# A change to a kernel

A Trainium2 kernel in raw Bass. Each change is traced through the code before it is run; then its result is given, and at the end why.

## The inputs

From the reference program:

~~~python
D_MODEL = 1024
BATCH = 1
SEQ = 256
DEPTH = 1
CHUNK = 64
D_MIX = 2 * D_MODEL
SSD_WIDTH = D_MIX // 2
SSD_HEAD_DIM = 64
SSD_HEADS = SSD_WIDTH // SSD_HEAD_DIM
SSD_GROUPS = 2
SSD_HPG = SSD_HEADS // SSD_GROUPS
SSD_STATE = 128
SSD_CONV = 4
SSD_CONV_CH = SSD_WIDTH + 2 * SSD_GROUPS * SSD_STATE
SC_WIDTH = D_MIX - SSD_WIDTH
SC_GROUP_DIM = 64
SC_GROUPS = SC_WIDTH // SC_GROUP_DIM
SC_CONV = 3
IN_COLS = SSD_WIDTH + SSD_CONV_CH + SSD_HEADS + 3 * SC_WIDTH
N_EXPERT_GROUPS = 4
EXPERTS_PER_GROUP = 8
N_EXPERTS = N_EXPERT_GROUPS * EXPERTS_PER_GROUP
TOP_K_IN_GROUP = 2
D_FF_EXPERT = D_MODEL // 2
EXPERT_BLOCK = 128
EPS = 1e-6
D_MIX_2 = D_MODEL
D_LRU = D_MIX_2 // 2
LRU_BLOCKS = 8
LRU_BLOCK = D_LRU // LRU_BLOCKS
CONV_WIDTH = 4
LRU_C = 8.0
GLA_HEADS = 4
GLA_DV = (D_MIX_2 - D_LRU) // GLA_HEADS
GLA_DK = GLA_DV // 2
GLA_K = GLA_HEADS * GLA_DK
GLA_V = GLA_HEADS * GLA_DV
GATE_RANK = 16
GATE_TAU = 16.0
D_FF = ((8 * D_MODEL // 3 + 255) // 256) * 256
def setup_inputs(seed=0):
    out = dict(first_inputs(seed))
    for name, value in second_inputs(seed + 1).items():
        if name != "x":
            out[name + "_2"] = value
    return out
def setup_inputs(seed=0):
    import zlib
    import numpy as np
    out = dict(_drawn_inputs(seed))
    spreads = {}
    factors = {'norm1_2': 2.931,
     'lru_ba_2': 42.729,
     'lru_bi_2': 33.63,
     'gla_b_alpha_2': 8.0,
     'gla_norm_2': 6.733,
     'norm2_2': 4.272,
     'final_norm_2': 7.755,
     'conv_b_2': 4.27}
    for name, (base, spread) in spreads.items():
        noise = np.random.default_rng([zlib.crc32(name.encode()), seed]).standard_normal(out[name].shape)
        drawn = base * np.exp(spread * noise) if base else spread * noise
        out[name] = __import__('jax').numpy.asarray(drawn.astype(out[name].dtype))
    for name, factor in factors.items():
        out[name] = (out[name] * factor).astype(out[name].dtype)
    return out
~~~

## The kernel

This version passes the check below. Parts that the changes do not touch are left out, as marked.

~~~python
from contextlib import ExitStack
import numpy as np
import concourse.bass as bass
from concourse import mybir
F32 = mybir.dt.float32
F32R = mybir.dt.float32r
I32 = mybir.dt.int32
ALU = mybir.AluOpType
ACT = mybir.ActivationFunctionType
AX_X = mybir.AxisListType.X
P = 128
T = 256
TB = T // P
D = 1024
KC = D // P
EPS = 1e-6
# ... lines 17 to 19 left out
XC = XBC // P
# ... lines 21 to 23 left out
NG, EPG, NE, FF = 4, 8, 32, 512
CAP = 32
ROUND = NE * CAP
# ... lines 27 to 34 left out
SLOTS = 6
# ... lines 36 to 47 left out
def bcast(ap, shape):
    return ap.broadcast_to(shape)
# ... lines 50 to 52 left out
def build(nc, ctx, x, w, out, stop=9):
    def sb(name, shape, dt=F32, where=ctx):
        return where.enter_context(nc.sbuf_tensor(name, shape, dt))
    def sem(name):
        return ctx.enter_context(nc.semaphore(name))
# ... lines 58 to 64 left out
    res = sb("res", [P, TB, D])
    ident = sb("ident", [P, P])
    m_le = sb("m_le", [P, P])
    m_gt = sb("m_gt", [P, P])
    ones = sb("ones", [P, P])
    blk64 = sb("blk64", [P, P])
    iota_f = sb("iota_f", [P, P])
    iota_p = sb("iota_p", [P, 1])
# ... lines 73 to 78 left out
    w_rt = sb("w_rt", [P, KC, NG + NE])
    w_al = sb("w_al", [RANK + 1, 256])
    sm = sb("sm", [P, 96])
    rounds_i = sb("rounds_i", [1, 2], I32)
    sp4 = sb("sp4", [P, 8, LC])
    bank = [ctx.enter_context(nc.psum_tensor(f"bank{i}", [P, 512], F32)) for i in range(8)]
    ph = ExitStack()
# ... lines 86 to 96 left out
    adt = sb("adt", [P, 8, TB, HEADS], where=ph)
    ef = sb("ef", [P, 2, HEADS], where=ph)
# ... lines 99 to 126 stand in the diff
    k_tok = sb("k_tok", [P, TB, 256], where=ph)
    v_tok = sb("v_tok", [P, TB, 512], where=ph)
# ... lines 129 to 134 left out
    gnorm = sb("gnorm", [P, P], where=ph)
# ... lines 136 to 142 left out
    def cols_unit(wt, *spans):
        u = len(units)
        parts, at = [], 0
        for c0, n in spans:
            dst = whole(u).rearrange("p (k n) -> p k n", k=KC)[:, :, at:at + n]
# ... lines 148 to 153 left out
        dst = whole(u)[:, 0:n * D].rearrange("p (k n) -> p k n", k=n)
        src = wt[chunk * P:(chunk + n) * P, :].rearrange("(k p) n -> p k n", p=P)
# ... lines 156 to 184 left out
    UA, GA = len(units), len(grans)
# ... lines 186 to 196 left out
    G_FF = len(grans)
# ... lines 198 to 213 left out
    GEND = len(grans)
    assert (UA, GA) == (15, 60) and sorted(GO) == list(range(FC)), sorted(GO)
    ld_x = sem("ld_x")
    ld_par = sem("ld_par")
    landed = [sem(f"landed{s}") for s in range(SLOTS)]
# ... lines 219 to 224 stand in the diff
    act_chain = sem("act_chain")
    pool_chain = sem("pool_chain")
    par_turned = sem("par_turned")
    par_ready = sem("par_ready")
    ss_act = sem("ss_act")
    ms_ready = sem("ms_ready")
    rstd_ready = sem("rstd_ready")
    nrm_dve = sem("nrm_dve")
    nrm_act = sem("nrm_act")
# ... lines 234 to 281 left out
    res_mix = sem("res_mix")
    stored = sem("stored")
    ld_fgain = sem("ld_fgain")
    lt_ready = sem("lt_ready")
    tok_turned = sem("tok_turned")
    tok_act = sem("tok_act")
    tok_dve = sem("tok_dve")
# ... lines 289 to 296 stand in the diff
    xt_kept = sem("xt_kept")
    gu_raw = sem("gu_raw")
# ... lines 299 to 306 left out
    moe_added = sem("moe_added")
    res_moe = sem("res_moe")
    res_mid = sem("res_mid")
    lam_ready = sem("lam_ready")
    c_const = sem("c_const")
    c_mask = sem("c_mask")
    ld_c = sem("ld_c")
# ... lines 314 to 350 left out
    res_mix2 = sem("res_mix2")
# ... lines 352 to 355 left out
    res_ffn = sem("res_ffn")
# ... lines 357 to 360 left out
    neg_half = sm[:, 8:24]
    N_ROWS_A = sum(tile == 0 for _, tile, _, _ in PROWS)
    N_SMALL = len(PROWS) + 3 + 2 + 1 + NG + 2
    def counter(semaphore):
        n = [0]
        def link(eng, ins):
            n[0] += 1
            ins.then_inc(semaphore, 1)
# ... lines 369 to 376 stand in the diff
        link_dve(dve, nc.vector.tensor_tensor_reduce(
            out=dst[:, 1, :], in0=src[:, 1, :], in1=src[:, 1, :], scale=1.0, scalar=0.0,
            op0=ALU.mult, op1=ALU.add, accum_out=sm[:, 1:2]))
        dve.wait_ge(ss_act, n + 1)
        nc.vector.tensor_scalar(sm[:, 2:4], sm[:, 0:2], 1.0 / D, EPS, ALU.mult, ALU.add).then_inc(ms_ready, 1)
        dve.wait_ge(rstd_ready, n + 1)
        nc.vector.tensor_scalar(dst[:, 0, :], src[:, 0, :], sm[:, 4:5], None, ALU.mult).then_inc(nrm_dve, 1)
    def norm_pool(pool, n):
        pool.wait_ge(ms_ready, n + 1)
        nc.gpsimd.tensor_tensor(sm[:, 4:6], sm[:, 2:4], neg_half[:, 0:2], ALU.pow).then_inc(rstd_ready, 1)
    def turn_pe(pe, n, t, src):
        pe.wait_ge(nrm_act, n + 1)
        pe.wait_ge(nrm_dve, n + 1)
        for c in range(KC):
            if t == 0 and TURN_BANK[c] == 4:
                pe.wait_ge(par_ready, 1)
            for b in range(TB):
                mm = nc.tensor.transpose(bank[TURN_BANK[c]][:, b * P:(b + 1) * P], src[:, b, c * P:(c + 1) * P], ident[:, :])
            mm.then_inc(turned, 1)
# ... lines 396 to 438 left out
    def turn_gran(pe, g, dst, a, t=None):
# ... lines 440 to 448 left out
    def flow_gran(pe, g, dsts, a, k0):
# ... lines 450 to 458 left out
        mm.then_inc(gran_used, 1)
# ... lines 460 to 465 left out
    def row_gran(pe, g, banks, a_chunk, first, last, free=None):
        pe.wait_ge(split_lo, g + 1)
        pe.wait_ge(split_hi, g + 1)
        for b in range(TB):
            for half in range(2):
                if free is not None:
                    pe.wait_ge(free[0], free[1] + 2 * b + half)
                for i, (wt, x_part) in enumerate(PASSES):
# ... lines 474 to 486 stand in the diff
        link_pool(pool, nc.gpsimd.tensor_tensor(u2, u, u, ALU.mult))
# ... lines 488 to 512 left out
        for name, tile, row, n in PROWS:
# ... lines 514 to 532 left out
    def _(sp):
        sp.dma_start(res[:, :, :], x.rearrange("(b p) d -> p b d", p=P)).then_inc(ld_x, 16)
        sp.wait_ge(ld_par, 16 * N_ROWS_A)
        for u in range(UA):
# ... lines 537 to 541 left out
            if u < 2:
                sp.wait_ge(*unit_landed(u))
            if u == 1:
                load_small(sp)
        if stop == 1:
            sp.wait_ge(res_mix, 1)
            sp.dma_start(out.rearrange("(b p) d -> p b d", p=P), res[:, :, :]).then_inc(stored, 16)
            sp.wait_ge(stored, 16)
            return
        def load_expert(x, e, of_pair, free):
            s = E_SLOT[of_pair]
            for n, name in enumerate(("w_gate", "w_up", "w_down")):
                if free is not None and n != 1:
                    sp.wait_ge(gu_raw if n == 0 else ye_raw, free)
# ... lines 556 to 558 left out
        for i in range(2):
            for s in range(3):
                u = max(u for u in range(UA) if u % SLOTS == E_SLOT[i] + s)
# ... lines 562 to 567 stand in the diff
        sp.wait_ge(routed, 1)
        n_rounds = sp.value_load(rounds_i[0:1, 0:1], min_val=1, max_val=T // CAP)
        with sp.If(n_rounds > 1):
# ... lines 571 to 574 left out
        if stop in (2, 3):
            sp.wait_ge(res_moe if stop == 2 else res_mid, 1)
            sp.dma_start(out.rearrange("(b p) d -> p b d", p=P), res[:, :, :]).then_inc(stored, 16)
            sp.wait_ge(stored, 16)
            return
        before_last = sp.value_load(rounds_i[0:1, 1:2], min_val=NE - 1, max_val=NE * T // CAP - 1)
        for u in range(UA, len(units)):
            s = u % SLOTS
            if u < UA + SLOTS:
                sp.wait_ge(ye_raw if s % 3 == 2 else gu_raw, before_last if s >= 3 else before_last + 1)
            else:
                sp.wait_ge(split_hi, last_gran[u - SLOTS] + 1)
# ... lines 587 to 592 stand in the diff
            sp.wait_ge(stored, 16)
            return
        for b in range(TB):
            sp.wait_ge(out_ready, b + 1)
            sp.dma_start(out[b * P:(b + 1) * P, :], nrm[:, b, :]).then_inc(stored, 16)
        sp.wait_ge(stored, 16 * TB)
    @block.gpsimd
    def _(pool):
        def mask(tile, op, step, mult, base=0):
# ... lines 602 to 694 left out
        log1p_pool(pool, sp4[:, 2, :], sp4[:, 3, :], sp4[:, 4, :], sp4[:, 5, :], sp4[:, 6, :])
# ... lines 696 to 721 stand in the diff
        act.wait_ge(ld_x, 16)
        norm_act(act, 0, res, xdt)
        act.wait_ge(par_turned, 1)
        nc.scalar.activation(par[:, 0:ROWS_A], bank[4][:, 0:ROWS_A], ACT.Copy).then_inc(par_ready, 1)
        act.wait_ge(par_ready, 1)
        turn_act(act, 0, "norm_mix")
        def copy_xbc(i):
            act.wait_ge(gran_used, i + 1)
# ... lines 730 to 734 left out
            nc.scalar.activation(cv[:, i % 3, :], bank[i % 4][:, 0:T], ACT.Copy,
                                 scale=pcol("ssd_conv_w", 3 * XC + i)).then_inc(xbc_copied, 1)
        def silu_xbc(i):
            act.wait_ge(conv_done, i + 1)
            dst = cv[:, i % 3, :] if i < KC else bc_t[:, i - KC, :]
            nc.scalar.activation(dst, cv[:, i % 3, :], ACT.Silu, bias=pcol("ssd_conv_b", i)).then_inc(silu_done, 1)
        def keep_x(i):
            act.wait_ge(x_turned, i + 1)
            src = bank[4 + i % 2][:, 0:T].rearrange("p (b c) -> p b c", b=TB)
# ... lines 744 to 837 left out
                    hi_ssd(n + 2 * (g == G_WO + 3))
# ... lines 839 to 846 stand in the diff
                                 scale=pcol("norm_ffn", c)).then_inc(tok_act, 1)
        act.wait_ge(margin, 1)
        nc.scalar.activation(r8[:, 5, :, 0:NG], r8[:, 4, :, 0:NG], ACT.Exp).then_inc(exp_ready, 1)
        act.wait_ge(margin, 2)
        nc.scalar.activation(r1[:, 5, :], r1[:, 4, :], ACT.Exp).then_inc(exp_ready, 1)
        act.wait_ge(routed, 1)
        n_rounds = act.value_load(rounds_i[0:1, 0:1], min_val=1, max_val=T // CAP)
        def expert_act(x, e):
# ... lines 855 to 857 left out
            nc.scalar.activation(h_t[:, :], bank[4][:, 0:P], ACT.Copy).then_inc(ht_kept, 1)
            act.wait_ge(ye_raw, x + 1)
            for j in range(2):
                ins = nc.scalar.activation(y_e[CAP * e:CAP * (e + 1), 256 * j:256 * (j + 1)],
                                           bank[2][CAP * j:CAP * (j + 1), 0:256], ACT.Copy)
            ins.then_inc(ye_act, 1)
        with act.Fori(0, n_rounds) as r:
# ... lines 865 to 882 stand in the diff
        turn_act(act, 1, "norm1_2")
# ... lines 884 to 890 left out
        for g in range(GA + 2, G_FF):
            hi(act, g)
            if g == GA + 2:
                act.wait_ge(c_mask, 1)
                act.wait_ge(z_raw, 1)
                nc.scalar.activation(z_t[0:RANK, :], bank[7][0:RANK, 0:T], ACT.Copy).then_inc(zt_kept, 1)
            if GA + 2 <= g < GA + 6:
                c = g - GA - 2
                act.wait_ge(gran_used, GA + c + 1)
                nc.scalar.activation(lpad[:, c, 3:T + 3], bank[c][:, 0:T], ACT.Copy).then_inc(lx_copied, 1)
# ... lines 901 to 945 left out
            if G_LG + 2 <= g < G_LG + 6:
                c = g - G_LG - 2
                act.wait_ge(gran_used, G_LG + c + 1)
                nc.scalar.activation(lgate[:, c, :], bank[c][:, 0:T], ACT.Gelu_apprx_tanh).then_inc(lgate_kept, 1)
            if g == G_LG + 3:
                act.wait_ge(o_raw, 1)
                act.wait_ge(upd_raw, 1)
                for n in range(2):
                    nc.scalar.activation(v_tok[:, n, :], bank[4 + n][:, :], ACT.Square).then_inc(o_sq, 1)
            if G_LG + 4 <= g < G_LG + 8:
                c = g - G_LG - 4
                act.wait_ge(lru_prod, c + 1)
                nc.scalar.activation(act_q[:, 0, c, :], nrm[:, 1, c * T:(c + 1) * T], ACT.Copy).then_inc(lru_hi, 1)
            if g == G_WO2 + 4:
                for b in range(TB):
                    act.wait_ge(gla_turned, b + 1)
                    nc.scalar.activation(act_q[:, 0, 4:8, b * P:(b + 1) * P],
                                         bank[6 + b][:, :].rearrange("p (c t) -> p c t", c=4), ACT.Copy)\
# ... lines 964 to 975 stand in the diff
            hi(act, g)
            for f in range(FC):
                if g == GU[f] + 2:
                    act.wait_ge(gran_used, GU[f] + 1)
# ... lines 980 to 982 left out
                if g == GU[f] + 3:
                    act.wait_ge(f_prod, f + 1)
                    if f >= 8:
# ... lines 986 to 992 stand in the diff
        dve.wait_ge(const_ready, 1)
        link_dve(dve, nc.vector.memset(sm[:, 24:25], EPS))
        norm_dve(dve, 0, res, xdt)
# ... lines 996 to 1010 left out
        def conv_xbc(i):
            dve.wait_ge(xbc_copied, i + 1)
            for tap in range(3):
                ins = nc.vector.scalar_tensor_tensor(out=cv[:, i % 3, :], in0=pad[:, i % 3, tap:tap + T],
# ... lines 1015 to 1104 left out
        for g in range(GA):
# ... lines 1106 to 1136 left out
            for h in range(2):
                for n in range(2 * h, 2 * h + 2):
                    if g == (G_SC + 21, G_WO)[h]:
                        norm_y(n)
                    if g == (G_SC + 22, G_WO + 1)[h]:
# ... lines 1142 to 1152 stand in the diff
            nc.vector.tensor_scalar(tok_t[:, c, :], bank[c % 4][:, 0:T], pcol("norm_ffn", c), None,
                                    ALU.mult).then_inc(tok_dve, 1)
        def by_token(v, n):
            return bcast(v.unsqueeze(2), [P, TB, n])
        def first_max(v, top, n, eq, at, best, hot):
            link_dve(dve, nc.vector.tensor_reduce(top, v, AX_X, ALU.max))
            link_dve(dve, nc.vector.tensor_tensor(eq, v, by_token(top, n), ALU.is_equal))
            link_dve(dve, nc.vector.scalar_tensor_tensor(
                out=at, in0=eq, scalar=-100.0, in1=bcast(iota_f[:, 0:n].unsqueeze(1), [P, TB, n]),
                op0=ALU.mult, op1=ALU.add))
# ... lines 1163 to 1172 stand in the diff
        def by_group(v):
            return v.rearrange("p b (g e) -> p b g e", g=NG)
        def over_experts(v):
# ... lines 1176 to 1182 stand in the diff
        first_max(r8[:, 6, :, :], r1[:, 2, :], EPG, r8[:, 2, :, :], r8[:, 3, :, :], r1[:, 7, :], r8[:, 7, :, :])
        link_dve(dve, nc.vector.scalar_tensor_tensor(out=r8[:, 8, :, :], in0=r8[:, 7, :, :], scalar=-3e38,
                                                     in1=r8[:, 6, :, :], op0=ALU.mult, op1=ALU.add))
        first_max(r8[:, 8, :, :], r1[:, 3, :], EPG, r8[:, 2, :, :], r8[:, 3, :, :], r1[:, 7, :], r8[:, 9, :, :])
        nc.vector.tensor_tensor(r1[:, 4, :], r1[:, 3, :], r1[:, 2, :], ALU.subtract).then_inc(margin, 1)
# ... lines 1188 to 1190 left out
        nc.vector.tensor_tensor(rt[:, 4, :, :], rt[:, 2, :, :], rt[:, 3, :, :], ALU.add).then_inc(member, 1)
# ... lines 1192 to 1194 left out
        link_dve(dve, nc.vector.tensor_scalar(r1[:, 6, :], r1[:, 5, :], 1.0, None, ALU.add))
        link_dve(dve, nc.vector.tensor_tensor(r1[:, 6, :], r1[:, 6, :], r1[:, 1, :], ALU.mult))
# ... lines 1197 to 1253 stand in the diff
                for s in range(2):
                    k = 8 * r + 2 * i + s
                    for half in range(2):
                        dve.wait_ge(xt_raw, 2 * k + half + 1)
                        nc.vector.tensor_tensor(
                            x_t[:, s, 4 * half:4 * half + 4, :],
# ... lines 1260 to 1266 stand in the diff
                        dve.wait_ge(gate_silu, x + 1)
                        nc.vector.tensor_tensor(h_e[:, :], h_e[:, :], bank[0][:, P:2 * P], ALU.mult)\
                          .then_inc(h_ready, 1)
                        dve.wait_ge(ye_raw, x + 1)
                        for j in range(2, 4):
                            ins = nc.vector.tensor_copy(y_e[CAP * e:CAP * (e + 1), 256 * j:256 * (j + 1)],
                                                        bank[2][CAP * j:CAP * (j + 1), 0:256])
# ... lines 1274 to 1298 stand in the diff
        for g in range(GA, GA + 2):
            lo(dve, g)
# ... lines 1301 to 1304 left out
        def conv_lru(c):
            dve.wait_ge(lx_copied, c + 1)
            dve.wait_ge(c_mask, 1)
            for tap in range(4):
                wc = pcol("conv_w_2", tap * LC + c)
                src = lpad[:, c, tap:tap + T]
# ... lines 1311 to 1314 left out
                ins = nc.vector.scalar_tensor_tensor(out=lx[:, c, :], in0=src, scalar=wc, in1=lx[:, c, :],
# ... lines 1316 to 1319 left out
        for g in range(GA + 2, G_FF):
# ... lines 1321 to 1379 left out
            if g == G_LG + 4:
# ... lines 1381 to 1387 left out
                for n in range(2):
                    v = v_tok[:, n, :].rearrange("p (c d) -> p c d", c=4)
                    gv = g_tok[:, :, :].rearrange("p b (c q d) -> p q (b c) d", c=2, q=2)[:, n]
                    ins = nc.vector.tensor_tensor(v, v, gv, ALU.mult)
                ins.then_inc(gla_ready, 1)
# ... lines 1393 to 1401 left out
            if g == G_WO2 + 4:
                for b in range(TB):
                    dve.wait_ge(gla_hi, b + 1)
                    nc.vector.tensor_tensor(act_q[:, 1, 4:8, b * P:(b + 1) * P],
# ... lines 1406 to 1415 stand in the diff
            lo(dve, g)
        turn_dve(dve, 2, "norm2_2")
        for g in range(G_FF + 2, GEND):
            lo(dve, g)
            for f in range(FC):
# ... lines 1421 to 1423 left out
                                            ALU.mult).then_inc(f_prod, 1)
                if g == GU[f] + 3:
# ... lines 1426 to 1438 stand in the diff
        pe.wait_ge(ld_par, 16 * N_ROWS_A)
# ... lines 1440 to 1564 left out
        for g in range(G_WO, GA):
# ... lines 1566 to 1576 left out
            row_gran(pe, g, bank[0:4], a, g == G_WO, g == GA - 1, (b_used, 5) if g == G_WO else None)
            if g < G_WO + 3:
# ... lines 1579 to 1602 stand in the diff
        nc.tensor.matmul(bank[5][:, 0:NE], m_lt[:, :], rt[:, 4, 0, :], start=True, stop=True)
        for o, last in ((NE, m_lt), (2 * NE, ones)):
# ... lines 1605 to 1621 stand in the diff
                                o = (4 * half + c) * P
                                mm = nc.tensor.matmul(bank[5 + half][:, c * P:(c + 1) * P], tok[:, b, o:o + P],
# ... lines 1624 to 1629 stand in the diff
                        turn = 16 * r + 4 * i + 2 * s + e // 2 + 1
# ... lines 1631 to 1641 left out
                        nc.tensor.transpose(bank[4][:, 0:P], h_e[:, :], ident[:, :]).then_inc(ht_raw, 1)
# ... lines 1643 to 1653 left out
                                                      start=(c == 0), stop=(c == FF // P - 1))
# ... lines 1655 to 1660 stand in the diff
                        nc.tensor.matmul(bank[M_BANK[q]][:, :], gmat[:, s, b * P:(b + 1) * P],
                                         y_e[:, half * 512:(half + 1) * 512], start=True, stop=True)\
# ... lines 1663 to 1670 stand in the diff
        def lru_gates(c):
            pe.wait_ge(lx_ready, c + 1)
            if c == 0:
                pe.wait_ge(ld_c, 16 * 5)
# ... lines 1675 to 1748 left out
        for g in range(G_WO2, G_FF):
# ... lines 1750 to 1755 left out
            if c == 2:
                pe.wait_ge(gla_ready, 1)
                for b in range(TB):
                    for h in range(4):
                        o = (2 * b + h // 2) * P
                        mm = nc.tensor.transpose(bank[6 + b][:, h * P:(h + 1) * P], v_tok[:, h % 2, o:o + P],
                                                 ident[:, :])
# ... lines 1763 to 1770 stand in the diff
        out_of = {g: f for f, g in GO.items()}
        for g in range(G_FF, GEND):
# ... lines 1773 to 1799 left out
~~~

## The check

Each version is built for the chip and then run in the instruction-level simulator with its race detector on. The run must end, and the outputs must be finite and agree with the reference within bounds. A version can fail by a data race, a semaphore race, a deadlock, NaN or inf, wrong values, a read of memory that it has not written, or a refusal by the build. The simulator fills memory that was never written with NaN and refuses most reads of bytes that still belong to an earlier tile.

## Change 1, to the kernel above

~~~diff
--- before.py
+++ after.py
@@ -99,28 +99,28 @@
     ph.close()
     ph = ExitStack()
     tok = sb("tok", [P, TB, D], where=ph)
-    moe = sb("moe", [P, TB, D], where=ph)
     x_t = sb("x_t", [P, 2, KC, P], where=ph)
     tok_t = x_t[:, :, :, :].rearrange("p a c t -> p (a c t)").rearrange("p (c t) -> p c t", c=KC)
     y_e = sb("y_e", [P, D], where=ph)
     fgain = sb("fgain", [P, D], where=ph)
     onehot = sb("onehot", [P, 2, TB, P], where=ph)
+    gated = sb("gated", [P, 2, TB, P], where=ph)
+    gtmp = sb("gtmp", [P, TB, P], where=ph)
     gmat = sb("gmat", [P, 2, T], where=ph)
-    gtmp = sb("gtmp", [P, 2, T], where=ph)
     h_e = sb("h_e", [P, P], where=ph)
     h_t = sb("h_t", [P, P], where=ph)
-    rows = sb("rows", [P, 4, T], where=ph)
     pos = sb("pos", [P, TB, 4], where=ph)
-    diag = y_e[:, :].rearrange("p (b k j) -> p b k j", b=TB, j=P)
-    rt = moe[:, 0, 0:12 * TB * NE].rearrange("p (n b e) -> p n b e", n=12, b=TB)
-    r8 = moe[:, 1, 0:16 * TB * EPG].rearrange("p (n b e) -> p n b e", n=16, b=TB)
-    r1 = moe[:, 1, 256:256 + 16 * TB].rearrange("p (n b) -> p n b", b=TB)
+    lgt = sb("lgt", [P, TB, NG + NE], where=ph)
+    rt = sb("rt", [P, 12, TB, NE], where=ph)
+    r8 = sb("r8", [P, 10, TB, EPG], where=ph)
+    r1 = sb("r1", [P, 16, TB], where=ph)
+    rank_i = sb("rank_i", [P, TB * NE + 1], I32, where=ph)
     m_lt = sb("m_lt", [P, P], where=ph)
     ph.close()
     ph = ExitStack()
-    nrm = sb("nrm", [P, TB, D], where=ph)
     lpad = sb("lpad", [P, LC, T + 3], where=ph)
     lx = sb("lx", [P, LC, T], where=ph)
+    nrm = sb("nrm", [P, TB, D], where=ph)
     lgate = sb("lgate", [P, LC, T], where=ph)
     lr = nrm[:, 0, :].rearrange("p (c t) -> p c t", c=LC)
     lru_w = sb("lru_w", [P, 2, LC, P], where=ph)
@@ -219,6 +219,7 @@
     const_ready = sem("const_ready")
     split_hi = sem("split_hi")
     split_lo = sem("split_lo")
+    bank_done = sem("bank_done")
     gran_used = sem("gran_used")
     landed_c = [sem(f"landed_c{s}") for s in range(SLOTS)]
     dve_chain = sem("dve_chain")
@@ -289,8 +290,8 @@
     logits_raw = sem("logits_raw")
     member = sem("member")
     rank_raw = sem("rank_raw")
-    diag_ready = sem("diag_ready")
-    rows_raw = sem("rows_raw")
+    gmat_raw = sem("gmat_raw")
+    gmat_kept = sem("gmat_kept")
     routed = sem("routed")
     built = sem("built")
     xt_raw = sem("xt_raw")
@@ -369,8 +370,10 @@
             eng.wait_ge(semaphore, n[0])
         return link
     link_dve, link_act, link_pool = counter(dve_chain), counter(act_chain), counter(pool_chain)
-    def norm_act(act, n, src, dst):
+    def norm_act(act, n, src, dst, block_1=None):
         nc.scalar.activation(dst[:, 0, :], src[:, 0, :], ACT.Square, accum_out=sm[:, 0:1]).then_inc(ss_act, 1)
+        if block_1 is not None:
+            act.wait_ge(*block_1)
         act.wait_ge(rstd_ready, n + 1)
         nc.scalar.activation(dst[:, 1, :], src[:, 1, :], ACT.Copy, scale=sm[:, 5:6]).then_inc(nrm_act, 1)
     def norm_dve(dve, n, src, dst):
@@ -474,13 +477,19 @@
                     mm = nc.tensor.matmul(banks[2 * b + half][:, :], a_chunk[:, x_part, b * P:(b + 1) * P],
                                           wt[:, g % 2, half * 512:(half + 1) * 512],
                                           start=(first and i == 0), stop=(last and i == 2))
+                if last and 2 * b + half < 3:
+                    mm.then_inc(bank_done, 1)
         mm.then_inc(gran_used, 1)
-    def add_res(dve, banks, done):
+    def add_res(dve, n, g, banks, done):
         for b in range(TB):
             for half in range(2):
                 r = res[:, b, half * 512:(half + 1) * 512]
+                if 2 * b + half < 3:
+                    dve.wait_ge(bank_done, 3 * n + 2 * b + half + 1)
+                else:
+                    dve.wait_ge(gran_used, g + 1)
                 ins = nc.vector.tensor_tensor(r, r, banks[2 * b + half][:, :], ALU.add)
-        ins.then_inc(done, 1)
+            ins.then_inc(done, 1)
     def small(i, n):
         return adt[:, i, :, :]
     def log1p_pool(pool, u, u2, q, dst, add):
@@ -562,6 +571,8 @@
                 sp.wait_ge(split_hi, last_gran[u] + 1)
                 sp.wait_ge(split_lo, last_gran[u] + 1)
             load_expert(i, i, i, None)
+        sp.wait_ge(res_mix, 2)
+        sp.dma_start(fgain[:, :], w["final_norm"].partition_broadcast(P)).then_inc(ld_fgain, 16)
         with sp.Fori(1, NE // 2) as j:
             for i in range(2):
                 load_expert(2 * j + i, 2 * j + i, i, 2 * j + i - 1)
@@ -587,6 +598,14 @@
                 sp.wait_ge(split_lo, last_gran[u - SLOTS] + 1)
             for dst, src in units[u]:
                 sp.dma_start(dst, src).then_inc(landed_c[s], 16)
+            if u == UA + SLOTS - 1:
+                sp.wait_ge(c_const, 1)
+                for n, name in enumerate(("lru_wa_2", "lru_wi_2")):
+                    for q in range(2):
+                        lo_, hi_ = 64 * q, 64 * q + 64
+                        sp.dma_start(lru_w[lo_:hi_, n, :, lo_:hi_],
+                                     w[name].rearrange("(c q) i j -> q i c j", q=2)[q]).then_inc(ld_c, 16)
+                sp.dma_start(gnorm[:, :], w["gla_norm_2"].partition_broadcast(P)).then_inc(ld_c, 16)
         if stop == 4:
             sp.wait_ge(res_mix2, 1)
             sp.dma_start(out.rearrange("(b p) d -> p b d", p=P), res[:, :, :]).then_inc(stored, 16)
@@ -696,26 +715,25 @@
         nc.gpsimd.tensor_scalar(sp4[:, 7, :], sp4[:, 5, :], -4.0, None, ALU.mult).then_inc(lam_ready, 1)
         if stop == 1:
             return
-        pool.wait_ge(res_mix, 1)
+        pool.wait_ge(res_mix, 2)
         link_pool(pool, nc.gpsimd.memset(m_lt[:, :], 1.0))
         nc.gpsimd.affine_select(out=m_lt[:, :], in_=m_lt[:, :], compare_op=ALU.is_gt, fill=0.0, base=0,
                                 pattern=[[1, P]], channel_multiplier=-1).then_inc(lt_ready, 1)
         norm_pool(pool, 1)
-        norm_pool(pool, 2)
+        pool.wait_ge(ms_ready, 3)
+        nc.gpsimd.tensor_tensor(sm[:, 80:84], sm[:, 76:80], neg_half[:, 0:4], ALU.pow).then_inc(rstd_ready, 1)
         if stop <= 3:
             return
         pool.wait_ge(res_mid, 1)
         nc.gpsimd.memset(lru_w[:, :, :, :], 0.0).then_inc(c_const, 1)
-        norm_pool(pool, 3)
         link_pool(pool, nc.gpsimd.memset(lpad[:, :, 0:3], 0.0))
         link_pool(pool, nc.gpsimd.memset(z_t[:, :], 1.0))
         link_pool(pool, nc.gpsimd.tensor_tensor(m_gtc[:, :], m_gt[:, :], blk64[:, :], ALU.mult))
         nc.gpsimd.memset(sm[:, 64:65], 1.0).then_inc(c_mask, 1)
         pool.wait_ge(o_ms, 1)
         nc.gpsimd.tensor_tensor(sm[:, 56:64], sm[:, 48:56], neg_half[:, 0:8], ALU.pow).then_inc(o_rstd, 1)
+        norm_pool(pool, 3)
         norm_pool(pool, 4)
-        if stop >= 5:
-            norm_pool(pool, 5)
     @block.scalar
     def _(act):
         load_rows(act, 0)
@@ -839,8 +857,7 @@
         if stop == 1:
             return
         act.wait_ge(res_mix, 1)
-        act.dma_start(fgain[:, :], w["final_norm"].partition_broadcast(P)).then_inc(ld_fgain, 16)
-        norm_act(act, 1, res, tok)
+        norm_act(act, 1, res, tok, (res_mix, 2))
         for c in range(0, KC, 2):
             act.wait_ge(tok_turned, c + 1)
             nc.scalar.activation(tok_t[:, c, :], bank[c % 4][:, 0:T], ACT.Copy,
@@ -865,18 +882,16 @@
             with act.Fori(0, NE // 4) as k:
                 for e in range(4):
                     expert_act(NE * r + 4 * k + e, e)
+        act.wait_ge(moe_added, NE * n_rounds + 1)
+        spare = x_t[:, :, :, :].rearrange("p a c t -> p a (c t)")
+        for b in range(TB):
+            nc.scalar.activation(spare[:, b, :], res[:, b, :], ACT.Square, accum_out=sm[:, 72 + b:73 + b])
         act.wait_ge(res_moe, 1)
-        norm_act(act, 2, res, tok)
+        nc.scalar.activation(y_e[:, :], tok[:, 0, :], ACT.Square, accum_out=sm[:, 74:75]).then_inc(ss_act, 1)
+        act.wait_ge(rstd_ready, 3)
+        nc.scalar.activation(nrm[:, 1, :], tok[:, 1, :], ACT.Copy, scale=sm[:, 83:84]).then_inc(nrm_act, 1)
         if stop <= 3:
             return
-        act.wait_ge(c_const, 1)
-        for n, name in enumerate(("lru_wa_2", "lru_wi_2")):
-            for q in range(2):
-                lo_, hi_ = 64 * q, 64 * q + 64
-                act.dma_start(lru_w[lo_:hi_, n, :, lo_:hi_],
-                              w[name].rearrange("(c q) i j -> q i c j", q=2)[q]).then_inc(ld_c, 16)
-        act.dma_start(gnorm[:, :], w["gla_norm_2"].partition_broadcast(P)).then_inc(ld_c, 16)
-        norm_act(act, 3, res, nrm)
         nc.scalar.activation(ws_hi[:, :, :], w_z[:, :, :], ACT.Copy).then_inc(narrow_hi, 1)
         for g in range(GA, GA + 2):
             hi(act, g)
@@ -964,12 +979,11 @@
                       .then_inc(gla_hi, 1)
         if stop == 4:
             act.wait_ge(res_mix2, 1)
-            norm_act(act, 4, res, nrm)
             return
         for g in range(G_FF, G_FF + 2):
             hi(act, g)
         act.wait_ge(res_mix2, 1)
-        norm_act(act, 4, res, nrm)
+        norm_act(act, 3, res, nrm, (res_mix2, 2))
         act.dma_start(fg2, w["final_norm_2"].partition_broadcast(P)).then_inc(ld_gain2, 16)
         turn_act(act, 2, "norm2_2")
         for g in range(G_FF + 2, GEND):
@@ -986,7 +1000,7 @@
                         act.wait_ge(gran_used, GO[f - 8] + 1)
                     nc.scalar.activation(act_q[:, 0, f % 8, :], lx[:, f % 4, :], ACT.Copy).then_inc(f_hi, 1)
         act.wait_ge(res_ffn, 1)
-        norm_act(act, 5, res, nrm)
+        norm_act(act, 4, res, nrm, (res_ffn, 2))
     @block.vector
     def _(dve):
         dve.wait_ge(ld_x, 16)
@@ -1142,11 +1156,10 @@
                         scale_y(n)
                     if g == (G_WO + 1, G_WO + 3)[h]:
                         lo_ssd(n)
-        dve.wait_ge(gran_used, GA)
-        add_res(dve, bank[0:4], res_mix)
+        add_res(dve, 0, GA - 1, bank[0:4], res_mix)
         if stop == 1:
             return
-        dve.wait_ge(res_mix, 1)
+        dve.wait_ge(res_mix, 2)
         norm_dve(dve, 1, res, tok)
         for c in range(1, KC, 2):
             dve.wait_ge(tok_turned, c + 1)
@@ -1163,10 +1176,10 @@
             link_dve(dve, nc.vector.tensor_reduce(best, at, AX_X, ALU.min))
             link_dve(dve, nc.vector.tensor_tensor(hot, at, by_token(best, n), ALU.is_equal))
         dve.wait_ge(logits_raw, 1)
-        lg = bank[6][:, 0:TB * 64].rearrange("p (b n) -> p b n", b=TB)
-        glog, g_hot = r8[:, 0, :, 0:NG], r8[:, 1, :, 0:NG]
-        nc.vector.tensor_copy(rt[:, 0, :, :], lg[:, :, NG:NG + NE])
-        link_dve(dve, nc.vector.tensor_copy(glog, lg[:, :, 0:NG]))
+        glog, elog, g_hot = lgt[:, :, 0:NG], lgt[:, :, NG:NG + NE], r8[:, 1, :, 0:NG]
+        for b in range(TB):
+            ins = nc.vector.tensor_copy(lgt[:, b, :], bank[6 + b][:, 0:NG + NE])
+        link_dve(dve, ins)
         first_max(glog, r1[:, 0, :], NG, r8[:, 2, :, 0:NG], r8[:, 3, :, 0:NG], r1[:, 7, :], g_hot)
         nc.vector.tensor_tensor(r8[:, 4, :, 0:NG], glog, by_token(r1[:, 0, :], NG), ALU.subtract)\
           .then_inc(margin, 1)
@@ -1176,7 +1189,7 @@
             return bcast(v.unsqueeze(3), [P, TB, NG, EPG])
         def over_groups(v):
             return bcast(v.unsqueeze(2), [P, TB, NG, EPG])
-        link_dve(dve, nc.vector.tensor_tensor(by_group(rt[:, 1, :, :]), by_group(rt[:, 0, :, :]),
+        link_dve(dve, nc.vector.tensor_tensor(by_group(rt[:, 1, :, :]), by_group(elog),
                                               over_experts(g_hot), ALU.mult))
         link_dve(dve, nc.vector.tensor_reduce(r8[:, 6, :, :], rt[:, 1, :, :].rearrange("p b (g e) -> p b e g", g=NG),
                                               AX_X, ALU.add))
@@ -1197,57 +1210,59 @@
         link_dve(dve, nc.vector.reciprocal(pos[:, :, 2], r1[:, 6, :]))
         link_dve(dve, nc.vector.tensor_tensor(pos[:, :, 3], pos[:, :, 2], r1[:, 5, :], ALU.mult))
         dve.wait_ge(rank_raw, 1)
-        nc.vector.tensor_copy(rt[:, 6, 0, :], bank[5][:, 2 * NE:3 * NE])
-        link_dve(dve, nc.vector.tensor_copy(rt[:, 5, :, :],
-                                            bank[5][:, 0:2 * NE].rearrange("p (b e) -> p b e", b=TB)))
-        nc.vector.tensor_reduce(r1[:, 8, 0:1], rt[:, 6, 0, :], AX_X, ALU.max)
-        link_dve(dve, nc.vector.tensor_scalar(rt[:, 7, :, :], rt[:, 5, :, :], float(CAP), None, ALU.is_ge))
-        link_dve(dve, nc.vector.tensor_scalar(r1[:, 9, 0:1], r1[:, 8, 0:1], float(CAP), 1.0, ALU.is_gt, ALU.add))
-        for n in range(2, T // CAP):
-            nc.vector.scalar_tensor_tensor(out=rt[:, 7, :, :], in0=rt[:, 5, :, :], scalar=float(CAP * n),
-                                           in1=rt[:, 7, :, :], op0=ALU.is_ge, op1=ALU.add)
-            link_dve(dve, nc.vector.scalar_tensor_tensor(
-                out=r1[:, 9, 0:1], in0=r1[:, 8, 0:1], scalar=float(CAP * n), in1=r1[:, 9, 0:1],
-                op0=ALU.is_gt, op1=ALU.add))
-        nc.vector.tensor_copy(rounds_i[:, 0:1], r1[0:1, 9, 0:1])
-        nc.vector.tensor_scalar(rounds_i[:, 1:2], r1[0:1, 9, 0:1], float(NE), -1.0, ALU.mult, ALU.add)
+        ranks, places = rt[:, 5:8, :, :].rearrange("p n b e -> p (n b e)"), \
+            rt[:, 8:11, :, :].rearrange("p n b e -> p (n b e)")
+        n_all = TB * NE + 1
+        nc.vector.tensor_copy(ranks[:, 0:n_all - 1], bank[5][:, 0:TB * NE])
+        link_dve(dve, nc.vector.tensor_reduce(r1[:, 8, 0:1], bank[5][:, 2 * NE:3 * NE], AX_X, ALU.max))
+        link_dve(dve, nc.vector.tensor_scalar(ranks[:, n_all - 1:n_all], r1[:, 8, 0:1], -1.0, None, ALU.add))
+        link_dve(dve, nc.vector.tensor_copy(rank_i[:, :], ranks[:, 0:n_all]))
+        link_dve(dve, nc.vector.tensor_scalar(rank_i[:, :], rank_i[:, :], CAP - 1, None, ALU.bitwise_and))
+        link_dve(dve, nc.vector.tensor_copy(places[:, 0:n_all], rank_i[:, :]))
         link_dve(dve, nc.vector.scalar_tensor_tensor(
-            out=rt[:, 8, :, :], in0=rt[:, 7, :, :], scalar=float(ROUND - CAP), in1=rt[:, 5, :, :],
+            out=places[:, 0:n_all], in0=places[:, 0:n_all], scalar=-1.0, in1=ranks[:, 0:n_all],
             op0=ALU.mult, op1=ALU.add))
+        slot = ranks[:, 0:TB * NE].rearrange("p (b e) -> p b e", b=TB)
+        full = places[:, 0:TB * NE].rearrange("p (b e) -> p b e", b=TB)
+        link_dve(dve, nc.vector.scalar_tensor_tensor(out=slot, in0=full, scalar=float(NE - 1), in1=slot,
+                                                     op0=ALU.mult, op1=ALU.add))
         link_dve(dve, nc.vector.scalar_tensor_tensor(
-            out=rt[:, 8, :, :], in0=bcast(iota_f[:, 0:NE].unsqueeze(1), [P, TB, NE]), scalar=float(CAP),
-            in1=rt[:, 8, :, :], op0=ALU.mult, op1=ALU.add))
+            out=slot, in0=bcast(iota_f[:, 0:NE].unsqueeze(1), [P, TB, NE]), scalar=float(CAP), in1=slot,
+            op0=ALU.mult, op1=ALU.add))
         for choice in range(2):
-            link_dve(dve, nc.vector.tensor_tensor(rt[:, 9 + choice, :, :], rt[:, 2 + choice, :, :],
-                                                  rt[:, 8, :, :], ALU.mult))
-            link_dve(dve, nc.vector.tensor_reduce(pos[:, :, choice], rt[:, 9 + choice, :, :], AX_X, ALU.add))
-        for b in range(TB):
-            nc.vector.tensor_tensor(diag[:, b, :, :], bcast(ident[:, :].unsqueeze(1), [P, 4, P]),
-                                    bcast(pos[:, b, :].unsqueeze(2), [P, 4, P]), ALU.mult).then_inc(diag_ready, 1)
-        nc.vector.memset(moe[:, :, :], 0.0).then_inc(routed, 1)
-        for b in range(TB):
-            dve.wait_ge(rows_raw, b + 1)
-            ins = nc.vector.tensor_copy(rows[:, :, b * P:(b + 1) * P],
-                                        bank[b][:, :].rearrange("p (k j) -> p k j", k=4))
-        ins.then_inc(moe_added, 1)
-        dve.wait_ge(moe_added, 1)
-        def build_group(s, last):
+            ins = nc.vector.tensor_tensor(rt[:, 2 + choice, :, :], rt[:, 2 + choice, :, :], slot, ALU.mult)
+        link_dve(dve, ins)
+        for choice in range(2):
+            ins = nc.vector.tensor_reduce(pos[:, :, choice], rt[:, 2 + choice, :, :], AX_X, ALU.add)
+        link_dve(dve, ins)
+        last = places[0:1, n_all - 1:n_all]
+        nc.vector.tensor_scalar(rounds_i[:, 0:1], last, 1.0 / CAP, 1.0, ALU.mult, ALU.add)
+        nc.vector.tensor_scalar(rounds_i[:, 1:2], last, float(NE - 1), None, ALU.add).then_inc(routed, 1)
+        def build_group(s, before):
+            def place(b, choice, dst, gate):
+                nc_args = (dst, iota_f[:, :], pos[:, b, choice:choice + 1])
+                if gate:
+                    return nc.vector.tensor_scalar(*nc_args, pos[:, b, 2 + choice:3 + choice], ALU.is_equal, ALU.mult)
+                return nc.vector.tensor_scalar(*nc_args, None, ALU.is_equal)
             for b in range(TB):
-                nc.vector.tensor_scalar(onehot[:, s, b, :], iota_f[:, :], pos[:, b, 0:1], None, ALU.is_equal)
-            for c in range(2):
-                ins = nc.vector.scalar_tensor_tensor(out=gtmp[:, c, :], in0=rows[:, c, :], scalar=iota_p[:, 0:1],
-                                                     in1=rows[:, 2 + c, :], op0=ALU.is_equal, op1=ALU.mult)
+                ins = place(b, 0, onehot[:, s, b, :], False)
             ins.then_inc(built, 1)
-            dve.wait_ge(built, 3 * last + 1)
+            dve.wait_ge(built, 4 * before + 1)
             for b in range(TB):
-                nc.vector.scalar_tensor_tensor(out=onehot[:, s, b, :], in0=iota_f[:, :], scalar=pos[:, b, 1:2],
-                                               in1=onehot[:, s, b, :], op0=ALU.is_equal, op1=ALU.add)
-            nc.vector.tensor_tensor(gmat[:, s, :], gtmp[:, 0, :], gtmp[:, 1, :], ALU.add).then_inc(built, 1)
-            dve.wait_ge(built, 3 * last + 2)
-            nc.vector.tensor_scalar(rows[:, 0:2, :], rows[:, 0:2, :], -float(P), None, ALU.add)
+                ins = nc.vector.scalar_tensor_tensor(out=onehot[:, s, b, :], in0=iota_f[:, :],
+                                                     scalar=pos[:, b, 1:2], in1=onehot[:, s, b, :],
+                                                     op0=ALU.is_equal, op1=ALU.add)
+            ins.then_inc(built, 1)
+            for b in range(TB):
+                place(b, 0, gated[:, s, b, :], True)
+                ins = place(b, 1, gtmp[:, b, :], True)
+            ins.then_inc(built, 1)
+            dve.wait_ge(built, 4 * before + 3)
+            nc.vector.tensor_tensor(gated[:, s, :, :], gated[:, s, :, :], gtmp[:, :, :], ALU.add)
             nc.vector.tensor_scalar(pos[:, :, 0:2], pos[:, :, 0:2], -float(P), None, ALU.add).then_inc(built, 1)
         build_group(0, 0)
-        dve.wait_ge(built, 3)
+        nc.vector.memset(sm[:, 67:68], 0.0).then_inc(moe_added, 1)
+        dve.wait_ge(built, 4)
         n_rounds = dve.value_load(rounds_i[0:1, 0:1], min_val=1, max_val=T // CAP)
         with dve.Fori(0, n_rounds) as r:
             with dve.Fori(0, NE // 8) as i:
@@ -1260,7 +1275,9 @@
                             bank[5 + half][:, :].rearrange("p (c j) -> p c j", c=4),
                             bcast(par[:, PCOLS["norm_ffn"] + 4 * half:PCOLS["norm_ffn"] + 4 * half + 4].unsqueeze(2),
                                   [P, 4, P]), ALU.mult).then_inc(xt_kept, 1)
-                    dve.wait_ge(built, 3 * k + 3)
+                    dve.wait_ge(gmat_raw, k + 1)
+                    nc.vector.tensor_copy(gmat[:, s, :], bank[5][:, 0:T]).then_inc(gmat_kept, 1)
+                    dve.wait_ge(built, 4 * k + 4)
                     build_group(1 - s, k + 1)
                     for e in range(4):
                         x = 4 * k + e
@@ -1274,25 +1291,29 @@
                         ins.then_inc(ye_dve, 1)
                     for q in range(4):
                         b, half = divmod(q, 2)
-                        v = moe[:, b, half * 512:(half + 1) * 512]
+                        v = res[:, b, half * 512:(half + 1) * 512]
                         dve.wait_ge(moe_raw, 4 * k + q + 1)
                         nc.vector.tensor_tensor(v, v, bank[M_BANK[q]][:, :], ALU.add).then_inc(moe_added, 1)
         dve.wait_ge(moe_added, NE * n_rounds + 1)
-        nc.vector.tensor_tensor(res[:, :, :], res[:, :, :], moe[:, :, :], ALU.add).then_inc(res_moe, 1)
-        if stop == 2:
-            return
-        dve.wait_ge(res_moe, 1)
-        norm_dve(dve, 2, res, tok)
         dve.wait_ge(ld_fgain, 16)
-        dve.wait_ge(nrm_dve, 3)
-        dve.wait_ge(nrm_act, 3)
         for b in range(TB):
-            ins = nc.vector.tensor_tensor(res[:, b, :], tok[:, b, :], fgain[:, :], ALU.mult)
+            nc.vector.tensor_tensor(tok[:, b, :], res[:, b, :], fgain[:, :], ALU.mult).then_inc(res_moe, 1)
+        dve.wait_ge(res_moe, 2)
+        link_dve(dve, nc.vector.tensor_tensor_reduce(
+            out=x_t[:, 0, :, :].rearrange("p c t -> p (c t)"), in0=tok[:, 1, :], in1=tok[:, 1, :], scale=1.0, scalar=0.0,
+            op0=ALU.mult, op1=ALU.add, accum_out=sm[:, 75:76]))
+        dve.wait_ge(ss_act, 3)
+        nc.vector.tensor_scalar(sm[:, 76:78], sm[:, 72:74], 1.0 / D, EPS, ALU.mult, ALU.add)
+        link_dve(dve, nc.vector.tensor_scalar(sm[:, 78:80], sm[:, 74:76], 1.0 / D, None, ALU.mult))
+        nc.vector.scalar_tensor_tensor(out=sm[:, 78:80], in0=sm[:, 76:78], scalar=EPS, in1=sm[:, 78:80],
+                                       op0=ALU.mult, op1=ALU.add).then_inc(ms_ready, 1)
+        dve.wait_ge(rstd_ready, 3)
+        nc.vector.tensor_scalar(nrm[:, 0, :], tok[:, 0, :], sm[:, 82:83], None, ALU.mult).then_inc(nrm_dve, 1)
+        for b in range(TB):
+            ins = nc.vector.tensor_scalar(res[:, b, :], tok[:, b, :], sm[:, 80 + b:81 + b], None, ALU.mult)
         ins.then_inc(res_mid, 1)
         if stop == 3:
             return
-        dve.wait_ge(res_mid, 1)
-        norm_dve(dve, 3, res, nrm)
         dve.wait_ge(narrow_hi, 2)
         nc.vector.tensor_tensor(ws_lo[:, :, :], w_z[:, :, :], ws_hi[:, :, :].bitcast(F32),
                                 ALU.subtract).then_inc(narrow_lo, 1)
@@ -1406,10 +1427,9 @@
                                             bank[6 + b][:, :].rearrange("p (c t) -> p c t", c=4),
                                             act_q[:, 0, 4:8, b * P:(b + 1) * P].bitcast(F32), ALU.subtract)\
                       .then_inc(gla_lo, 1)
-        dve.wait_ge(gran_used, G_FF)
-        add_res(dve, bank[0:4], res_mix2)
-        dve.wait_ge(res_mix2, 1)
-        norm_dve(dve, 4, res, nrm)
+        add_res(dve, 1, G_FF - 1, bank[0:4], res_mix2)
+        dve.wait_ge(res_mix2, 2)
+        norm_dve(dve, 3, res, nrm)
         if stop == 4:
             return
         for g in range(G_FF, G_FF + 2):
@@ -1426,13 +1446,12 @@
                     dve.wait_ge(f_hi, f + 1)
                     nc.vector.tensor_tensor(act_q[:, 1, f % 8, :], lx[:, f % 4, :],
                                             act_q[:, 0, f % 8, :].bitcast(F32), ALU.subtract).then_inc(f_lo, 1)
-        dve.wait_ge(gran_used, GEND)
-        add_res(dve, bank[4:8], res_ffn)
-        dve.wait_ge(res_ffn, 1)
-        norm_dve(dve, 5, res, nrm)
+        add_res(dve, 2, GEND - 1, bank[4:8], res_ffn)
+        dve.wait_ge(res_ffn, 2)
+        norm_dve(dve, 4, res, nrm)
         dve.wait_ge(ld_gain2, 16)
         for b in range(TB):
-            dve.wait_ge(nrm_dve if b == 0 else nrm_act, 6)
+            dve.wait_ge(nrm_dve if b == 0 else nrm_act, 5)
             nc.vector.tensor_tensor(nrm[:, b, :], nrm[:, b, :], fg2, ALU.mult).then_inc(out_ready, 1)
     @block.tensor
     def _(pe):
@@ -1579,24 +1598,23 @@
                 sum_sc(1, g - G_WO + 1)
         if stop == 1:
             return
-        pe.wait_ge(res_mix, 1)
+        pe.wait_ge(res_mix, 2)
         pe.wait_ge(nrm_act, 2)
         pe.wait_ge(nrm_dve, 2)
-        for c in range(KC):
-            if c >= 4:
-                if c % 2 == 0:
-                    pe.wait_ge(tok_act, (c - 4) // 2 + 1)
-                else:
-                    pe.wait_ge(tok_dve, (c - 5) // 2 + 1)
-            for b in range(TB):
-                mm = nc.tensor.transpose(bank[c % 4][:, b * P:(b + 1) * P], tok[:, b, c * P:(c + 1) * P], ident[:, :])
-            mm.then_inc(tok_turned, 1)
-        pe.wait_ge(tok_act, KC // 2)
-        pe.wait_ge(tok_dve, KC // 2)
-        for b in range(TB):
-            for k in range(KC):
-                mm = nc.tensor.matmul(bank[6][:, b * 64:b * 64 + NG + NE], tok_t[:, k, b * P:(b + 1) * P],
-                                      w_rt[:, k, :], start=(k == 0), stop=(k == KC - 1))
+        for c in range(KC + 2):
+            if c < KC:
+                if c >= 4:
+                    pe.wait_ge(*((tok_act, (c - 4) // 2 + 1) if c % 2 == 0 else (tok_dve, (c - 5) // 2 + 1)))
+                for b in range(TB):
+                    mm = nc.tensor.transpose(bank[c % 4][:, b * P:(b + 1) * P], tok[:, b, c * P:(c + 1) * P],
+                                             ident[:, :])
+                mm.then_inc(tok_turned, 1)
+            if c >= 2:
+                k = c - 2
+                pe.wait_ge(tok_act if k % 2 == 0 else tok_dve, k // 2 + 1)
+                for b in range(TB):
+                    mm = nc.tensor.matmul(bank[6 + b][:, 0:NG + NE], tok_t[:, k, b * P:(b + 1) * P],
+                                          w_rt[:, k, :], start=(k == 0), stop=(k == KC - 1))
         mm.then_inc(logits_raw, 1)
         pe.wait_ge(lt_ready, 1)
         pe.wait_ge(member, 1)
@@ -1605,17 +1623,13 @@
             nc.tensor.matmul(bank[5][:, o:o + NE], ones[:, :], rt[:, 4, 0, :], start=True, stop=False)
             mm = nc.tensor.matmul(bank[5][:, o:o + NE], last[:, :], rt[:, 4, 1, :], start=False, stop=True)
         mm.then_inc(rank_raw, 1)
-        for b in range(TB):
-            pe.wait_ge(diag_ready, b + 1)
-            nc.tensor.matmul(bank[b][:, :], ones[:, :], diag[:, b, :, :], start=True, stop=True)\
-              .then_inc(rows_raw, 1)
         pe.wait_ge(routed, 1)
         n_rounds = pe.value_load(rounds_i[0:1, 0:1], min_val=1, max_val=T // CAP)
         with pe.Fori(0, n_rounds) as r:
             with pe.Fori(0, NE // 8) as i:
                 for s in range(2):
                     k = 8 * r + 2 * i + s
-                    pe.wait_ge(built, 3 * k + 3)
+                    pe.wait_ge(built, 4 * k + 2)
                     for half in range(2):
                         for c in range(4):
                             for b in range(TB):
@@ -1624,6 +1638,10 @@
                                                       onehot[:, s, b, :], start=(b == 0), stop=(b == TB - 1))
                         mm.then_inc(xt_raw, 1)
                     pe.wait_ge(xt_kept, 2 * k + 2)
+                    pe.wait_ge(built, 4 * k + 4)
+                    for b in range(TB):
+                        mm = nc.tensor.transpose(bank[5][:, b * P:(b + 1) * P], gated[:, s, b, :], ident[:, :])
+                    mm.then_inc(gmat_raw, 1)
                     for e in range(4):
                         x = 4 * k + e
                         s0 = E_SLOT[e % 2]
@@ -1655,6 +1673,7 @@
                         mm.then_inc(ye_raw, 1)
                     pe.wait_ge(ye_act, 4 * k + 4)
                     pe.wait_ge(ye_dve, 4 * k + 4)
+                    pe.wait_ge(gmat_kept, k + 1)
                     for q in range(4):
                         b, half = divmod(q, 2)
                         pe.wait_ge(moe_added, 4 * k + (2 if q == 3 else 1))
@@ -1663,8 +1682,7 @@
                           .then_inc(moe_raw, 1)
         if stop <= 3:
             return
-        pe.wait_ge(res_mid, 1)
-        turn_pe(pe, 3, 1, nrm)
+        turn_pe(pe, 2, 1, nrm)
         pe.wait_ge(turn_lo, 2 * KC)
         pe.wait_ge(narrow_lo, 2)
         narrow_gran(pe, bank[7][0:RANK, 0:T]).then_inc(z_raw, 1)
@@ -1763,8 +1781,8 @@
                     mm.then_inc(gla_turned, 1)
         if stop == 4:
             return
-        pe.wait_ge(res_mix2, 1)
-        turn_pe(pe, 4, 2, nrm)
+        pe.wait_ge(res_mix2, 2)
+        turn_pe(pe, 3, 2, nrm)
         in_of = {}
         for f in range(FC):
             in_of[GU[f] - 1], in_of[GU[f]] = (f, 0), (f, 1)
~~~

### Trace

1. Hunks in order.
- Phase 2 tiles: `moe`, `rows` and `diag` go; `gated`, `lgt`, `rt`, `r8`, `r1` and `rank_i` become tiles, and `gtmp` changes shape. In phase 3, `nrm` moves behind `lpad` and `lx`.
- Semaphores: `bank_done`, `gmat_raw` and `gmat_kept` arrive; `diag_ready` and `rows_raw` go.
- `norm_act` gets `block_1`. `row_gran` and `add_res` signal and wait per bank; `res_mix`, `res_mix2` and `res_ffn` now count to 2.
- SP: takes over the `fgain`, `lru_w` and `gnorm` loads.
- Pool: `norm_pool(2)` becomes a 4-wide pow from `sm[:,76:80]` to `sm[:,80:84]`; later norms are renumbered.
- ACT: new Squares into `x_t` (as `spare`) and `y_e`; a Copy into `nrm[:,1,:]`.
- DVE: `lgt` logits, integer rank arithmetic, a new `build_group` with 4 increments, a `gmat` copy from bank 5, MoE sums added into `res`, and a fused double norm.
- PE: router matmuls interleaved with the turns in banks 6 and 7; `gated` transposed in bank 5.

2. Layout in bytes per partition. Phase 2: `tok` 0..8192, `x_t` 8192..16384, `y_e` 16384..20480, `fgain` 20480..24576. Phase 3, if packed in order: `lpad` is 4·259·4 = 4144, `lx` 4160..8256, `nrm` 8256..16448, `lgate` to 20544, `lru_w` after it. Removing `moe` (8192) and `rows` (4096) against the added tiles leaves growth small or negative, so no space sum is needed.

3. `bank_done`: the last granule increments it for 2b+half = 0, 1, 2. `add_res` n=0 waits 1, 2, 3 and then `gran_used` GA; n=1 waits 4, 5, 6. `ins.then_inc(done, 1)` fires once per b, giving 2. PE waits for `res_mix` 2 before its turns. The counts close.

4. Is the rank arithmetic exact? With maximum load 70, the last rank is 69, 69 & 31 = 5, the place is 64, `rounds_i[0]` = 64/32+1 = 3 and `rounds_i[1]` = 64+31 = 95 = 32·3−1. A slot is rank + 31·64, the old 992·2. Ranks are small integers, and the raw AND runs on an int32 tile. Each dependent step is linked. `rt[:,5:8]` holds 192 elements, which covers 65. This closes.

5. `built`: group 0 makes it 1 to 4. PE at k=0 waits 2 for `onehot` and 4 for `gated`. DVE waits `gmat_raw` 1, copies bank 5, waits `built` 4 and builds group 1 with `before`=1, whose waits are 5 and 7. At k=1 PE waits 6 and then 8. Rebuilding `onehot[:,1-s]` comes after `gmat_raw` k+1, which follows PE's reads of the older group. `gtmp` is rewritten after `built` 4k+4. `pos` is changed only after `built` 4·before+3. The sequence closes at the middle and last trips too.

6. Bank 5: the transposes follow `xt_kept` 2k+2. The next xt matmul comes after `pe.wait_ge(gmat_kept, k + 1)`. The `gmat[:,s]` reuse at k+2 follows DVE's `moe_raw` waits for k. `M_BANK` is left out; its `q == 3` wait is unchanged.

7. `moe_added`: the memset of `sm[:,67:68]` gives the 1 and each group gives 4, so 8 groups per round give 32 and the total is NE·n_rounds+1. ACT and DVE both wait on that value.

8. The fused norm starts from that common point. ACT runs:
`act.wait_ge(moe_added, NE * n_rounds + 1)`
`nc.scalar.activation(spare[:, b, :], res[:, b, :], ACT.Square, accum_out=sm[:, 72 + b:73 + b])` for b = 0, 1.
`spare` is `x_t` rearranged "p a c t -> p a (c t)", so b=0 writes `x_t[:,0]` (8192..12288) and b=1 writes `x_t[:,1]`. Neither Square increments a semaphore. ACT then waits `res_moe` 1, squares `tok[:,0]` into `y_e` and increments `ss_act` to 3.

9. DVE runs: wait `moe_added`, wait `ld_fgain` 16, multiply into `tok[:,0]` and `tok[:,1]` (`res_moe` 1, 2), `dve.wait_ge(res_moe, 2)`, then `tensor_tensor_reduce(out=x_t[:, 0, :, :].rearrange("p c t -> p (c t)"), ...)`. This also writes 8192..12288. Is it ordered after ACT's b=0 Square?
- `moe_added` and `res_moe` are incremented by DVE itself, and `ld_fgain` by an SP DMA started long before.
- The only wait on ACT's progress is `dve.wait_ge(ss_act, 3)`, and it stands after the reduce.
- In the other direction, ACT's b=0 Square waits only on `moe_added`, which DVE raised before the reduce.
Two engines therefore write the same 4096 bytes on all partitions with no ordering edge. The Trainium skill's overview page says that engines run in parallel and order only through semaphores, and calls unsynced concurrent access to one memory a real hazard.

10. Could an earlier ACT event cover it? The latest one DVE saw is `ye_act`, through PE and `moe_raw`, which precedes these Squares. It does not cover them. By time, ACT's first Square would likely finish before two DVE multiplies of 1024 end, and both outputs are discarded. The values would probably be right, but timing is not an ordering.

11. The rest of this area. ACT reads `tok[:,0]` after `res_moe` 1. DVE overwrites `res` only after `rstd_ready` 3, which follows `ss_act` 3 and so ACT's reads of `res`. `nrm[:,0]` (8256..12352) touches `x_t[:,1]` by 64 bytes, covered by `ss_act` 3. ACT's `nrm[:,1]` begins at 12352, past the DVE scratch, and its 64-byte overlap with `y_e` is ordered through `rstd_ready`. Pool's `lru_w` and `lpad` memsets follow `res_mid`, by which time `fgain` and `tok[:,0]` have been read.

12. Norm algebra: with m = mean(res²)+EPS and q = mean((res·g)²), the rstd of the second norm applied to `tok` is (q + EPS·m)^-0.5, which matches `sm[:,78:80]`. `res` gets m^-0.5. The values agree. Semaphore indices: `ss_act`, `nrm_act` and `nrm_dve` reach 3 here, and the later norms use 4 and 5, which fits `turn_pe` 2 and 3 and the final wait of 5.

13. Weighing: counts, arithmetic and aliasing close where printed. The one open item is the unordered double write of `x_t[:,0]` by ACT and DVE. It is present on every schedule as a missing edge, so the race detector is forecast to report it. Left-out lines (phase-1 tiles under `tok`, the earlier use of bank 7) are not judged.

Verdict before the run: it fails with a data race (chance of passing: 14 in 100).

### Result

The version failed with a data race.

~~~text
RaceCondition: Single-core race (core 0)
WRITE(x_t) without proper synchronization with prior op WRITE(x_t) which is Activation instruction #312, but this WRITE is only synchronized with Activation instructions through #311.
Prior Instruction I-956 : ACT Activation wait:S[moe_added]>=R[Activation_tmp_953] out=[dt.float32@x_t_set:[[2048, 128], [1, 1024]], dt.float32@sm_set+72:[[96, 128], [1, 1]]] in=[dt.float32@res_set:[[2048, 128], [1, 1024]], 0, 1, 0] func=ActivationFunctionType.Square 
Current Instruction I-2132 : DVE TENSOR_TENSOR_REDUCE wait:S[res_moe]>=2 out=[dt.float32@x_t_set:[[2048, 128], [1, 1024]], dt.float32@sm_set+75:[[96, 128], [1, 1]]] in=[dt.float32@tok_set+1024:[[2048, 128], [1, 1024]], dt.float32@tok_set+1024:[[2048, 128], [1, 1024]], 0, 1] isa_opcode=174 verify=True op_name=TENSOR_TENSOR_REDUCE rd1_en=True subdim=0 shape=CustomDveShape.TTSS imm2=0.0 row=1 perf_max=0 stateful=False 
~~~

## Trying a fix

Step 9 found it: DVE's I-2132 is the reduce, waiting only for `res_moe` 2; ACT's I-956, instruction #312, is the `b=0` Square into the same half of `x_t`. DVE is synchronized only through #311. Separate scratch removes the conflict; `fgain` is dead after both multiplies.

~~~diff
--- before.py
+++ after.py
@@ -1301,5 +1301,5 @@
         dve.wait_ge(res_moe, 2)
         link_dve(dve, nc.vector.tensor_tensor_reduce(
-            out=x_t[:, 0, :, :].rearrange("p c t -> p (c t)"), in0=tok[:, 1, :], in1=tok[:, 1, :], scale=1.0, scalar=0.0,
+            out=fgain[:, :], in0=tok[:, 1, :], in1=tok[:, 1, :], scale=1.0, scalar=0.0,
             op0=ALU.mult, op1=ALU.add, accum_out=sm[:, 75:76]))
         dve.wait_ge(ss_act, 3)
~~~

The discarded products go to `fgain`, whose load DVE has awaited through `ld_fgain` and whose last reads are covered by `res_moe` 2. Its 1024 columns match, and no count or space changes. Later tiles over these bytes are likely first written after `res_mid` or the following turns, which come after the linked reduce. The main risk is a later race hidden behind this one, in the left-out third phase or at the earlier per-bank releases. Chance of passing: 77 in 100.

The patched version passed the check.

The run confirms that moving the scratch to `fgain` removes the reported race and that no further failure follows in the check; the patched version was not run on a chip. It cures the fault: the two writes no longer share bytes. No wait is added, so the overlap of ACT and DVE stays, and no part of the change is given up. The forecast's order for later tiles is printed for Pool's memset of `lru_w`, which waits for `res_mid`; for other tiles it rests in part on left-out lines. The printed code shows no second place to mend.

## Why change 1 failed

The deciding rule is the one in the Trainium skill's overview: engines are ordered only by semaphores. Before the change, `norm_act` squared into `dst[:, 0, :]` and `norm_dve` reduced into `dst[:, 1, :]`, so the scratch halves were disjoint without a wait.

By the code, a chip would not be harmed (not run): nothing reads either output and the `accum_out` columns 72 and 75 differ.

The trace in hindsight. The forecast of a data race was right. Steps 8, 9 and 10 decided it and hold: step 9 found the `ss_act` wait placed too late, and step 10 ruled out `ye_act` as cover. Step 10's timing ("would likely finish before") is a guess. The byte offsets in steps 2 and 11 rest on in-order packing. Steps 6 and 13 leave `M_BANK`, the phase-1 tiles and bank 7 to left-out lines. The patched version keeps the printed counts and rank arithmetic of steps 3 to 7 and 12 and the overlaps of step 11, and the check reported no fault in them.

To carry over. When a reduction on one engine gets a throwaway `out` buffer, check that every access of the same bytes by another engine is ordered before or after that write by semaphore waits; an unread output still counts as a write to the race detector.
